# A change to a kernel

A Trainium2 kernel in raw Bass. Each change is traced through the code before it is run; then its result is given, and at the end why.

## The inputs

From the reference program:

~~~python
D_MODEL = 1024
BATCH = 1
SEQ = 512
DEPTH = 1
CHUNK = 64
EPS = 1e-6
MLA_HEADS = 8
MLA_Q_RANK = 384
MLA_KV_RANK = 256
MLA_NOPE = 64
MLA_ROPE = 32
MLA_V = 64
MLA_QK = MLA_NOPE + MLA_ROPE
ROPE_THETA = 10000.0
Q_BLOCK = 128
RWKV_HEADS = 8
RWKV_HEAD = 64
RWKV_DIM = RWKV_HEADS * RWKV_HEAD
W_LORA = 64
A_LORA = 64
G_LORA = 128
LN_X_EPS = 64e-5
MIX_WIDTH = MLA_HEADS * MLA_V + RWKV_DIM
MLA_COLS = MLA_Q_RANK + MLA_KV_RANK + MLA_ROPE
RWKV_COLS = 3 * RWKV_DIM + W_LORA + A_LORA + G_LORA
IN_COLS = MLA_COLS + RWKV_COLS
MLA_SPLITS = (MLA_Q_RANK, MLA_Q_RANK + MLA_KV_RANK)
RWKV_SPLITS = (RWKV_DIM, 2 * RWKV_DIM, 3 * RWKV_DIM, 3 * RWKV_DIM + W_LORA, 3 * RWKV_DIM + W_LORA + A_LORA)
PEER_HEADS = 8
N_KEYS = 128
N_EXPERTS = N_KEYS * N_KEYS
PEER_DQ = 256
PEER_DHALF = PEER_DQ // 2
PEER_TOPK = 16
TOK_BLOCK = 128
CONV_CH = D_MODEL // 2
CONV_K = 31
CONV_GROUPS = 8
POOL_CH = D_MODEL // 2
POOL_WINDOWS = (2, 4, 8, 16)
N_POOL_GROUPS = len(POOL_WINDOWS)
FFN_K = 3
def setup_inputs(seed=0):
    out = dict(first_inputs(seed))
    for name, value in second_inputs(seed + 1).items():
        if name != "x":
            out[name + "_2"] = value
    return out
def setup_inputs(seed=0):
    import zlib
    import numpy as np
    out = dict(_drawn_inputs(seed))
    spreads = {}
    factors = {'g_cq': 2.83,
     'g_qnorm': 2.874,
     'g_knorm': 3.053,
     'g_attn_out': 9.706,
     'w2': 2.963,
     'a0': 2.846,
     'ln_x_w': 14.013,
     'ln_x_b': 13.756,
     'g_ffn': 8.037,
     'b_ada_2': 8.0,
     'b_dw_a_2': 8.0,
     'ln_a_g_2': 200.0,
     'ln_a_b_2': 200.0,
     'pool_scale_2': 164.107,
     'ln1_b_2': 2.854,
     'b_dw_f_2': 27.502,
     'ln2_b_2': 2.831}
    for name, (base, spread) in spreads.items():
        noise = np.random.default_rng([zlib.crc32(name.encode()), seed]).standard_normal(out[name].shape)
        drawn = base * np.exp(spread * noise) if base else spread * noise
        out[name] = __import__('jax').numpy.asarray(drawn.astype(out[name].dtype))
    for name, factor in factors.items():
        out[name] = (out[name] * factor).astype(out[name].dtype)
    return out
~~~

## The kernel

This version passes the check below. Parts that the changes do not touch are left out, as marked.

~~~python
from contextlib import ExitStack
import numpy as np
import concourse.bass as bass
from concourse import mybir
ALU = mybir.AluOpType
ACT = mybir.ActivationFunctionType
F32 = mybir.dt.float32
I32 = mybir.dt.int32
U32 = mybir.dt.uint32
AX = mybir.AxisListType.X
P = 128
S = 512
NT = S // P
D = 1024
KD = D // P
# ... lines 16 to 30 left out
NK = 128
# ... lines 32 to 35 left out
def ring_slot(turn):
    return turn % 7 if turn < SEVEN else (turn - SEVEN) % RING
def ring_before(turn):
    if turn == SEVEN + 7:
        return None
    before = turn - (7 if turn < SEVEN + 7 else RING)
    return before if before >= 0 else None
def ring_uses(turn):
    before = ring_before(turn)
# ... lines 45 to 54 left out
GATES_AT = 124
HALF_FROM, MUL_AT, CONV_FROM = 32, 100, 112
def half_step_at(t, k):
    if t == 2 and k >= HALF_FROM:
        return k - HALF_FROM
    return k + P - HALF_FROM if t == 3 else None
def conv_step_at(t, k):
    c = k - CONV_FROM if t == 2 else k + P - CONV_FROM if t == 3 else -1
    return c if 0 <= c < 4 * CONV_K else None
CH = 4096
NWR = 3
JOBS = [
    ("hT", 4, 4), ("pm", 4, 4), ("cT", 3, 2), ("q", 4, 4), ("kv", 4, 4), ("qkT", 14, 8),
# ... lines 68 to 75 stand in the diff
_a = _d = 0
for _name, _na, _nd in JOBS:
    FIRST_A[_name], FIRST_D[_name] = _a, _d
    _a, _d = _a + _na, _d + _nd
PR_EARLY, PR_IN_ATT = 6, 12
def pr_after(u):
    m = PR_EARLY + (u - 2) // 3
    return m if (u - 2) % 3 == 0 and PR_EARLY <= m < PR_IN_ATT else None
def unit_job(u):
    return FIRST_A["att"] + u + sum(pr_after(v) is not None for v in range(u))
def pr_job(m):
    if m < PR_EARLY:
        return FIRST_A["qkT"] + m
    return FIRST_A["att"] + 4 * (m - PR_EARLY) + 3 if m < PR_IN_ATT else FIRST_A["pr"] + m - PR_IN_ATT
def chain_a(c):
    return FIRST_A["chain"] + 3 * c + (0, 2, 4, 5)[c]
def ada_job(i):
    if i >= 10:
        return chain_a(i - 10) + 3
    return FIRST_A["ada1"] + 2 * (i - 1) if i > 0 else FIRST_A["ada0"]
SCORE_AT = 104
def query_steps(k):
    return range(min(5 * k // 4, P), min(5 * (k + 1) // 4, P))
# ... lines 99 to 105 stand in the diff
        at[name] = (n, n + w)
        n += w
    return at, n
CONST, NCONST = _cols([("ident", P), ("ones", P), ("sel", P), ("lowrow", P), ("negrow", P),
                       ("level", LEVELS * P), ("strict", P), ("incl", P), ("heads", P), ("head2", 2),
                       ("invfreq", HALF), ("iota", TOPK), ("cnt", 4 * 16)])
VECS = [("g_mix", 8), ("mu", 14), ("g_cq", 3), ("g_ckv", 2), ("w0", 4), ("a0", 4), ("k_k", 4), ("k_a", 4),
        ("r_k", 4), ("c", 8), ("b_mod", 32), ("w_conv", 4 * CONV_K), ("b_conv", 4), ("ln_a_g", 4),
        ("ln_a_b", 4), ("pool_scale", 8), ("w_ff", 44 * 3), ("b_ff", 44)]
VEC, NVEC = _cols(VECS)
ROW1, NROW1 = _cols([("g_q", DQK), ("g_k", DQK), ("g_attn", RD), ("ln_x_w", RD), ("ln_x_b", RD)])
ROW2, NROW2 = _cols([("b_g1", D), ("b_g2", D), ("ln1_g", D), ("ln1_b", D), ("ln2_g", D), ("ln2_b", D)])
def constants():
# ... lines 119 to 142 left out
def build(nc, x, pos, cst, vec, row1, gffn, row2, w_in, w_uq, w_uk, w_uv, lora, w_o, w_pq, keys, uv,
          w_ada, w_in2, w_pw, w_pool, w_out, w_up, w_down, out):
    with ExitStack() as ctx:
        def sb(name, shape, dt=F32):
            return ctx.enter_context(nc.sbuf_tensor(name, shape, dt))
        X = sb("X", [P, NT, D])
        HN = sb("HN", [P, NT, D])
        HT = sb("HT", [P, KD, S])
# ... lines 151 to 165 left out
        def ar(a, n, *dims):
            v = AR[:, a:a + n]
            if len(dims) == 1:
                return v.rearrange("p (a b) -> p a b", a=dims[0])
            if len(dims) == 2:
                return v.rearrange("p (a b c) -> p a b c", a=dims[0], b=dims[1])
            return v
# ... lines 173 to 175 left out
        names = ["a_full", "a_free", "d_full", "d_free", "dve", "act",
                 "in_x", "in_const", "in_gffn", "in_row2", "out_done",
                 "xn", "xn2", "xn3", "xn4",
                 "cn", "qk_normed", "masked", "smax", "probs", "raw_used", "lora_in", "prt",
                 "kx_sq", "kr", "rkk", "rexp", "rhat",
                 "ct", "x1", "xp", "tmid", "state", "ycomb",
# ... lines 182 to 194 left out
        QK = ar(0, 6144).rearrange("p (t g d) -> p t g d", t=NT, g=2 * H)
        QKT = ar(6144, 8192, 2 * H)
        VA = ar(14336, 2048, NT)
        CT = ar(16384, 2560, 5)
        PM = ar(18944, 2688, NT)
        PB = ar(18944, 1024, 2)
        PT = ar(19968, 1024, 2)
        RT, KT, VT, LT = (ar(2048 * i, 2048, 4) for i in range(4))
        SG, CS, AT, KK, GT, E1, E2 = (ar(2048 * i, 2048, 4) for i in range(4, 11))
        RAW = ar(16384, 4 * 513, 4)
        RAWX = ar(20992, 3 * 513, 3)
        def raw_rows(m):
            return RAW[:, m % 7, :] if m % 7 < 4 else RAWX[:, m % 7 - 4, :]
        VTOK = HT[:, 0:4, :]
        KTOK, BTOK = SG, CS
        MT, CTL, XI, ZI = VT, LT, E1, E2
        XP = HT[:, 4:8, :]
        XTS = WR[:, 0, :].rearrange("p (q c n) -> p q c n", q=4, n=P)
        UR64 = HN[0:64, :, 512:1024]
        BY_HALF = [0, 2, 4, 6, 1, 3, 5, 7]
        def XT(h):
            a = 512 * BY_HALF.index(h)
            return WR[:, 0, a:a + 512]
        MATS = [ar(4096, 3072).rearrange("p (m h n) -> p m h n", m=3, h=H),
                ar(18432, 3072).rearrange("p (m h n) -> p m h n", m=3, h=H)]
        FS = [ar(4096 + 3072, 1024, 2), ar(18432 + 3072, 1024, 2)]
        UV = AR[:, 0:RING * 2048].rearrange("p (r n) -> p r n", r=RING)
        QPT0 = ar(18432, 2048, 16)
        QPT = [WR[:, 2, 0:2048].rearrange("p (m n) -> p m n", m=16), WR[:, 2, 2048:4096].rearrange("p (m n) -> p m n", m=16), ar(18432, 2048, 16)]
        ADAROW = [HN[:, i % 2 if i < 10 else 2, 512:1024] for i in range(12)]
        SS = [ar(20480, 2048), None, ar(20480, 2048), RW]
        def score(t, g):
            return HT[:, g // 2, P * (g % 2):P * (g % 2) + P] if t == 1 else SS[t][:, P * g:P * g + P]
        CAND = ar(16384, 2048)
        GF = C[:, CONST["lowrow"][0]:CONST["lowrow"][0] + D]
        ROWDIAG = CAND
        YAP1 = ar(18432, 4 * 286, 4)
        SGA1 = ar(19576, 1024, 4)
        CV1 = SGA1
        GA1 = ar(20600, 2048, 8)
        UP1 = HN[:, 0, :].rearrange("p (a b) -> p a b", a=4)
        GB1 = [HN[:, 1, :].rearrange("p (a b) -> p a b", a=4), HN[:, 2, :].rearrange("p (a b) -> p a b", a=4)]
        def y0(k):
            return HT[:, 4 + k // 2, P + P * (k % 2):2 * P + P * (k % 2)]
        def y0_half(i):
            return HT[:, 4 + 2 * i:6 + 2 * i, P:3 * P].rearrange("p a (b n) -> p a b n", b=2)
        def x0(k):
            return HT[:, 4 + k, 3 * P:4 * P] if k < 4 else HT[:, k, 0:P]
        SGA = ar(0, 2048, 4)
        PO = ar(0, 2048, 4)
        YAP = ar(2048, 4 * 542, 4)
        UP = ar(4216, 4 * 528, 4)
        CV = ar(6328, 2048, 4)
        GA = ar(8376, 4096, 8)
        GB = ar(12472, 4096, 8)
        R2 = ar(16600, NROW2)
        MG = HT
        EQ = VT
        FT = ar(0, NF * S, NF)
        HT4 = ar(11264, 4096, 8)
        UR = HN.rearrange("p a b -> p (a b)")[:, 0:4 * 514].rearrange("p (a b) -> p a b", a=4)
        UC = HT[:, 0:4, :]
# ... lines 257 to 263 left out
        st_a = small(64)
# ... lines 265 to 295 left out
        HOME = [WR[:, i, :] for i in range(NWR)] + [ar(4096 * i, 4096) for i in range(3)] + [ar(14336, 2048), WR[:, 2, 2048:4096], WR[:, 2, 0:2048]]
        SLOTS = []
        def col_chunk(w, c0, w_cols, chan, job, k=KD):
            chunks.append((k * w_cols, w[:, c0:c0 + w_cols].rearrange("(k p) n -> p k n", p=P), k, chan, job))
        col_chunk(w_in, 0, 512, "a", FIRST_A["pm"] + 3)
        col_chunk(w_in, 512, 160, "d", FIRST_D["pm"] + 3)
        col_chunk(w_uq, 0, 768, "d", FIRST_D["q"] + 3, 3)
        chunks.append((1024, w_uk.rearrange("(k p) n -> p k n", p=P), 2, "d", FIRST_D["kv"] + 3))
        chunks.append((1024, w_uv.rearrange("(k p) n -> p k n", p=P), 2, "d", FIRST_D["kv"] + 3))
        for i, w in enumerate((512, 512, 512, 256)):
            col_chunk(w_in, MLA_COLS + 512 * i, w, "a", pr_job(4 * i + 3) if i < 3 else FIRST_A["lora"] + 11)
        chunks.append((1024, lora, 1, "a", FIRST_A["lora"] + 11))
        SLOTS += [0, 1, 2, 0, 1, 2, 0, 1, 2, 7]
# ... lines 309 to 325 stand in the diff
            col_chunk(w_in2, 512 * i, 512, "a", half_job(4 * q + 3))
        for i, (ch, j) in zip(in2_order, in2_last):
            col_chunk(w_in2, 512 * i, 512, ch, (FIRST_A if ch == "a" else FIRST_D)["in2"] + j)
        chunks.append((1024, w_pool.rearrange("g p n -> p g n"), 4, "d", FIRST_D["yb"] + 7))
        chunks.append((4096, w_pw.rearrange("(k p) n -> p k n", p=P), 4, "d", FIRST_D["pw"] + 7))
        for i in range(2):
            col_chunk(w_out, 512 * i, 512, "d", FIRST_D["wout"] + 8 + i)
        for i in range(11):
            col_chunk(w_up, 512 * i, 512, "a", FIRST_A["up"] + 4 * i + 3)
        for i in range(6):
            k = min(4, NF - 4 * i)
            chunks.append((k * D, w_down[512 * i:512 * i + k * P, :].rearrange("(k p) n -> p k n", p=P), k, "down", i))
        SLOTS += [i % NWR for i in range(len(chunks) - len(SLOTS))]
        EARLIER = [[j for j in range(i) if SLOTS[j] == SLOTS[i]] for i in range(len(chunks))]
        s_down = ctx.enter_context(nc.semaphore("down_chunk"))
        CNUM = {}
        at = 0
        for nm, cnt in (("pm", 2), ("uq", 1), ("uk", 1), ("uv", 1), ("pr", 4), ("lora", 1), ("ada", 12),
                        ("wo", 2), ("pq", 4), ("keys", 1), ("pq1", 1), ("keys2", 1), ("pq3", 1), ("pq0", 1), ("in2a", 7), ("in2", 7), ("pool", 1), ("pw", 1), ("wout", 2), ("up", 11),
                        ("down", 6)):
            CNUM[nm] = at
            at += cnt
        assert at == len(chunks)
        def chunk(pe, number, k=None):
            cols, _, kk, _, _ = chunks[number]
            pe.wait_ge(w_sem[SLOTS[number]], 16 * (len(EARLIER[number]) + 1))
            return HOME[SLOTS[number]][:, 0:cols].rearrange("p (k n) -> p k n", k=k or kk)
        block = ctx.enter_context(nc.Block())
        @block.sync
        def _(sp):
            for t in range(NT):
                sp.dma_start(X[:, t, :], x[P * t:P * t + P, :]).then_inc(s["in_x"], 16)
            sp.dma_start(C[:, :], cst).then_inc(s["in_const"], 16)
            sp.dma_start(V[:, :], vec).then_inc(s["in_const"], 16)
            sp.dma_start(RW[:, 0:NROW1], row1).then_inc(s["in_const"], 16)
            sp.dma_start(posi[:, :], pos).then_inc(s["in_const"], 16)
            def load(i):
                cols, src, k, _, _ = chunks[i]
                if EARLIER[i]:
                    _, _, _, chan, job = chunks[EARLIER[i][-1]]
                    if chan == "down":
                        sp.wait_ge(s_down, job + 1)
                    else:
                        sp.wait_ge(s[chan + "_full"], job + 1)
                elif SLOTS[i] == 8:
                    sp.wait_ge(s["a_full"], FIRST_A["s"] + 4)
                elif SLOTS[i] == 7:
                    sp.wait_ge(s["a_full"], pr_job(3) + 1)
                elif SLOTS[i] in (3, 6):
                    sp.wait_ge(s["a_full"], chain_a(3) + 3)
                elif SLOTS[i] > 3:
                    sp.wait_ge(s["a_full"], chain_a(2) + 3)
                dst = HOME[SLOTS[i]][:, 0:cols]
                if len(src.shape) == 3:
                    dst = dst.rearrange("p (k n) -> p k n", k=k)
                sp.dma_start(dst, src).then_inc(w_sem[SLOTS[i]], 16)
            for i in range(len(chunks)):
                load(i)
                if i == CNUM["ada"] + 11:
                    sp.wait_ge(s["ct"], 4 * (LEVELS - 2))
                    sp.dma_start(GF, gffn).then_inc(s["in_gffn"], 16)
                if i == CNUM["wout"]:
                    sp.wait_ge(s["row2free"], 1)
                    sp.wait_ge(s["moved"], 4)
                    sp.wait_ge(s["pooled"], 4)
                    sp.dma_start(R2, row2).then_inc(s["in_row2"], 16)
            for t in range(NT):
                for half in range(2):
                    sp.wait_ge(s["fin"], 2 * t + half + 1)
                    sl = slice(512 * half, 512 * half + 512)
                    sp.dma_start(out[P * t:P * t + P, sl], X[:, t, sl]).then_inc(s["out_done"], 16)
            sp.wait_ge(s["out_done"], 32 * NT)
        @block.tensor
        def _(pe):
            cnt = {"a": 0, "d": 0}
            def bank(chan):
                j = cnt[chan]
# ... lines 403 to 418 left out
            def turn_block(ready, t, chans):
                pe.wait_ge(s[ready], t + 1)
                for i in range(2):
                    transposes(chans[i], [HN[:, t, P * k:P * k + P] for k in range(4 * i, 4 * i + 4)])
            def turn(ready, count=1):
                for k in range(KD):
                    if k == 0:
                        pe.wait_ge(s[ready], NT * count)
                    transposes("ad"[k % 2], [HN[:, t, P * k:P * k + P] for t in range(NT)])
            pe.wait_ge(s["in_const"], 64)
            turn("xn")
            pe.wait_ge(s["a_free"], FIRST_A["pm"])
            pe.wait_ge(s["d_free"], FIRST_D["pm"])
            w0_, w1_ = chunk(pe, 0), chunk(pe, 1)
            for t in range(NT):
                product("a", [(HT[:, k, P * t:P * t + P], w0_[:, k, :]) for k in range(KD)])
            for t in range(NT):
                product("d", [(HT[:, k, P * t:P * t + P], w1_[:, k, :]) for k in range(KD)], 160)
            pe.wait_ge(s["cn"], NT)
            for g in range(5):
                transposes("ad"[g % 2], [PM[:, t, P * g:P * g + P] for t in range(NT)])
            pe.wait_ge(s["a_free"], FIRST_A["q"])
            pe.wait_ge(s["d_free"], FIRST_D["q"])
            uq = chunk(pe, CNUM["uq"])
            for t in range(NT):
                for half in range(2):
                    product("ad"[half], [(CT[:, k, P * t:P * t + P], uq[:, k, 384 * half:384 * half + 384])
                                         for k in range(3)], 384)
            uk, uvw = chunk(pe, CNUM["uk"]), chunk(pe, CNUM["uv"])
# ... lines 448 to 450 left out
            def projection(m):
                w = chunk(pe, CNUM["pr"] + m // 4)
                product("a", [(w[:, k, P * (m % 4):P * (m % 4) + P], HT[:, k, :]) for k in range(KD)])
# ... lines 454 to 456 left out
            for g in range(2 * H):
                transposes("ad"[g % 2], [QK[:, t, g, :] for t in range(NT)], P, DQK)
            pe.wait_ge(s["a_free"], FIRST_A["att"])
            pe.wait_ge(s["d_free"], FIRST_D["att"])
            pe.wait_ge(s["masked"], 2 * H)
            units = [(t, h) for t in range(NT) for h in range(H)]
            for u in range(len(units) + 2):
# ... lines 464 to 473 left out
                if u >= 2:
                    t, h = units[u - 2]
                    pe.wait_ge(s["d_free"], FIRST_D["att"] + (1 if u == 2 else 2 * (u - 2)))
# ... lines 477 to 482 left out
            def modulation_rows(i):
                w = chunk(pe, CNUM["ada"] + i)
# ... lines 485 to 504 left out
            lw = chunk(pe, CNUM["lora"], 1)[:, 0, :]
# ... lines 506 to 546 left out
            fa, fz, fd = FIRST_A["inv"], FIRST_A["invz"], FIRST_D["invz"]
            pe.wait_ge(s["a_free"], fa)
            pe.wait_ge(s["d_free"], FIRST_D["inv"])
# ... lines 550 to 592 left out
            fd = FIRST_D["chain"]
# ... lines 594 to 613 left out
            for c in range(NT):
# ... lines 615 to 618 left out
                if c == NT - 1:
                    turn_block("ycomb", 0, "ad")
# ... lines 621 to 654 left out
            pe.wait_ge(s["a_free"], FIRST_A["x0"])
            pe.wait_ge(s["d_free"], FIRST_D["wo0"])
            w = [chunk(pe, CNUM["wo"] + half) for half in range(2)]
            for half in range(2):
                product("d", [(y0(k), w[half][:, k, :]) for k in range(KD)])
            turn_block("xn2", 0, "ad")
            pe.wait_ge(s["a_free"], FIRST_A["pq0"])
            pe.wait_ge(s["d_free"], FIRST_D["yT"])
            for m in range(16):
                wq = chunk(pe, CNUM["pq"] + m // 4)
                product("a", [(wq[:, k, P * (m % 4):P * (m % 4) + P], x0(k)) for k in range(KD)], P)
            def scores(q, g4):
                b = bank("a")
                for i in range(4):
                    g = 4 * g4 + i
                    ins = nc.tensor.matmul(b[:, P * i:P * i + P], q[:, g, :], kw[:, g, :], start=True, stop=True)
                full("a", ins)
            kw = chunk(pe, CNUM["keys"], 16)
            pe.wait_ge(s["a_free"], FIRST_A["s0"])
            for g4 in range(4):
                scores(QPT0, g4)
            for t in range(1, NT):
                if t == 1:
                    pe.wait_ge(s["ycomb"], NT)
# ... lines 679 to 692 stand in the diff
                wq = chunk(pe, CNUM["pq1"] if m // 4 == 1 else CNUM["pq"] + m // 4)
                product("a", [(wq[:, k, P * (m % 4):P * (m % 4) + P], HT[:, k, P:2 * P]) for k in range(KD)], P)
            def query_step(c):
                m, k = PQ_THIRD[c // KD], c % KD
                wq = chunk(pe, (CNUM["pq0"], CNUM["pq1"], CNUM["pq"] + 2, CNUM["pq3"])[m // 4])
                if k == 0:
                    b_pq[0] = bank("a")
                ins = nc.tensor.matmul(b_pq[0][:, 0:2 * P], wq[:, k, P * (m % 4):P * (m % 4) + P], HT[:, k, 2 * P:S],
                                       start=(k == 0), stop=(k == KD - 1))
                if k == KD - 1:
                    full("a", ins)
            b_half = [None]
            def half_step(c):
                m, k = c // KD, c % KD
                w = chunk(pe, CNUM["in2a"] + m // 4)
                if c == 0:
                    pe.wait_ge(s["a_free"], half_job(0))
                if k == 0:
                    b_half[0] = bank("a")
                ins = nc.tensor.matmul(b_half[0][:, 0:2 * P], w[:, k, P * (m % 4):P * (m % 4) + P], HT[:, k, 0:2 * P],
                                       start=(k == 0), stop=(k == KD - 1))
                if k == KD - 1:
                    full("a", ins)
            for j in range(16):
                query(j)
# ... lines 718 to 723 stand in the diff
                    if k == TURN_AT and t > 0:
                        turn_block("xn3", t - 1, "aa")
                    if k == ROWS_AT and t == NT - 1:
                        pe.wait_ge(s["rowdiag"], 8)
                        for i in range(4):
                            product("a", [(cc("ones"), ROWDIAG[:, 512 * i:512 * i + 512])])
                    j = ring_slot(NSEL * t + k)
                    pe.wait_ge(s["diag"], NSEL * t + k + 1)
                    for half in range(2):
                        ins = nc.tensor.matmul(acc[half], DG[:, j, :], UV[:, j, D + 512 * half:D + 512 * half + 512],
                                               start=(k == 0), stop=(k == NSEL - 1))
                        if k == NSEL - 1:
                            full("d", ins)
# ... lines 737 to 740 left out
                    if t == 0:
                        for c in query_steps(k):
                            query_step(c)
                        if SCORE_AT <= k < SCORE_AT + 8:
                            if k == SCORE_AT:
                                kw = chunk(pe, CNUM["keys2"], 16)
                                pe.wait_ge(s["a_free"], FIRST_A["s2"])
# ... lines 748 to 750 left out
            w = chunk(pe, CNUM["in2"])
            first = [bank("a") for m in range(4)]
            for m in range(4):
                for k in range(KD):
                    nc.tensor.matmul(first[m][:, 0:P], w[:, k, P * m:P * m + P], HT[:, k, 2 * P:3 * P],
                                     start=(k == 0), stop=(k == KD - 1))
            turn_block("xn3", NT - 1, "dd")
            pe.wait_ge(s["d_free"], FIRST_D["in2"])
            for m in range(4):
                for k in range(KD):
                    ins = nc.tensor.matmul(first[m][:, P:2 * P], w[:, k, P * m:P * m + P], HT[:, k, S - P:S],
                                           start=(k == 0), stop=(k == KD - 1))
                full("a", ins)
            for i in range(1, 7):
                w = chunk(pe, CNUM["in2"] + i)
                for m in range(4):
# ... lines 767 to 769 left out
                    product("d" if i == 1 else "a",
                            [(w[:, k, P * m:P * m + P], HT[:, k, 2 * P:S]) for k in range(KD)], 2 * P)
            pe.wait_ge(s["convsq"], 4)
            product("d", [(cc("ones"), HN[:, q, 0:512]) for q in range(4)])
            w = chunk(pe, CNUM["pool"])
# ... lines 775 to 778 left out
            w = chunk(pe, CNUM["pw"])
# ... lines 780 to 782 left out
            w = [chunk(pe, CNUM["wout"] + half) for half in range(2)]
            for t in range(NT):
                for half in range(2):
                    product("d", [(MG[:, k, P * t:P * t + P], w[half][:, k, :]) for k in range(KD)])
                if t >= 1:
                    turn_block("xn4", t - 1, "ad")
            pe.wait_ge(s["a_free"], FIRST_A["up"])
            pe.wait_ge(s["d_free"], FIRST_D["up"] - 2)
            w = chunk(pe, CNUM["up"])
# ... lines 792 to 796 left out
            turn_block("xn4", NT - 1, "dd")
            pe.wait_ge(s["d_free"], FIRST_D["up"])
# ... lines 799 to 803 left out
            for i in range(1, 11):
                w = chunk(pe, CNUM["up"] + i)
# ... lines 806 to 808 left out
            def down(w, i, kk, t, half):
# ... lines 810 to 813 left out
                if k == NF - 1:
                    full("ad"[half], ins)
            for i in range(3):
                w = chunk(pe, CNUM["down"] + i)
# ... lines 818 to 825 left out
            for t in range(NT):
                for half in (1, 0):
                    for i in range(3, 6):
                        if t == 0 and half == 1:
                            w[i - 3] = chunk(pe, CNUM["down"] + i)
# ... lines 831 to 833 left out
        def _(act):
# ... lines 835 to 845 left out
            def turned_block(dst, t, k0, scale=None, bias=None):
                b = take()
                if scale is None:
                    tell(nc.scalar.copy(dst[:, k0:k0 + 4, P * t:P * t + P],
                                        b.rearrange("p (k n) -> p k n", k=4)), "a_free")
                    return
                for i in range(4):
                    k = k0 + i
                    tell(A(dst[:, k, P * t:P * t + P], b[:, P * i:P * i + P], ACT.Identity, scale=scale(k),
                           bias=bias(k)), "a_free" if i == 3 else "act")
            def roots(*tiles):
                for v in tiles:
                    act.wait_ge(s["var"], n["rstd"] + 1)
                    tell(A(v, v, ACT.Sqrt), "rstd")
            def ffv(t):
                return ffst[:, 14 * t + 13:14 * t + 14]
            roots(st_a[:, 0:4])
            act.wait_ge(s["in_const"], 64)
            tell(A(csil2, vv("c"), ACT.Silu), "csil")
            turned(HT, lambda k: vv("g_mix", k))
# ... lines 866 to 871 left out
            roots(st_a[:, 8:16])
# ... lines 873 to 886 left out
            for t in range(NT):
                roots(st_a[:, 16:32])
# ... lines 889 to 894 left out
            for t in range(NT):
                for h in range(H):
# ... lines 897 to 899 left out
                    if u >= 2:
                        act.wait_ge(s["d_full"], FIRST_D["att"] + (1 if u == 2 else 2 * u - 4))
# ... lines 902 to 904 left out
                    tell(nc.scalar.copy(st_a[:, 63:64], rsum[:, u:u + 1]), "a_free")
# ... lines 906 to 925 left out
            roots(rsum)
# ... lines 927 to 933 left out
            act.wait_ge(s["d_full"], FIRST_D["tok"])
            tell(A(E2[:, :, :], CS[:, :, :], ACT.Exp, scale=KAPPA), "rexp")
            act.wait_ge(s["Lm"], 3)
            act.wait_ge(s["d_full"], FIRST_D["tok"] + 4)
# ... lines 938 to 948 left out
            for lev in range(1, LEVELS):
                rows = slice(0, P) if lev < LEVELS - 1 else slice(64, P)
                for q in range(4):
                    b = take()
                    if lev > 1:
                        act.wait_ge(s["d_full"], FIRST_D["invz"] + 8 * (lev - 2) + 2 * q + 2)
                    tell(nc.scalar.copy(ZI[rows, q, :], b[rows, :]), "a_free")
                if lev in (2, 3):
                    roots(cosb[:, 32 * (lev - 2):32 * (lev - 2) + 16])
            for c in range(NT):
# ... lines 959 to 962 left out
                for i, dst in enumerate((FS[c % 2][:, 0, :], FS[c % 2][:, 1, :], HN[:, c, 512:1024])):
                    if c == NT - 1 and i == 1:
                        roots(st_a[:, 16:24])
                    tell(nc.scalar.copy(dst, take()), "a_free")
                if c < 2:
                    modulation(10 + c, 11 + c)
                if c in (1, 2):
                    roots(st_a[:, 16:24])
            roots(st_a[:, 0:1])
            tell(nc.scalar.copy(HT[:, 4:8, 3 * P:4 * P], take().rearrange("p (k n) -> p k n", k=4)), "a_free")
            roots(st_a[:, 16:24])
            for m in range(16):
                tell(nc.scalar.copy(QPT0[:, m, :], take()[:, 0:P]), "a_free")
            for g4 in range(4):
# ... lines 977 to 987 stand in the diff
                    tell(nc.scalar.copy(HT[:, 2 * g4:2 * g4 + 2, 0:2 * P], b.rearrange("p (k n) -> p k n", k=2)), "a_free")
                else:
                    tell(nc.scalar.copy(SS[t][:, 512 * g4:512 * g4 + 512], b), "a_free")
            def query_both(j):
                b = take()
                for t in (2, 3):
                    ins = nc.scalar.copy(QPT[t - 1][:, PQ_THIRD[j], :], b[:, P * (t - 2):P * (t - 1)])
                    tell(ins, "a_free" if t == 3 else "act")
            for j in range(16):
                tell(nc.scalar.copy(QPT[0][:, PQ_SECOND[j], :], take()[:, 0:P]), "a_free")
            for g4 in range(4):
                scores(1, g4)
            def gate_exp(t):
                act.wait_ge(s["topk"], t + 1)
                tell(A(GATE[:, t % 2, :], GATE[:, t % 2, :], ACT.Exp), "geluv")
            def turned_both(t):
                for k0 in (0, 4):
                    turned_block(HT, t, k0, lambda k: modc[:, 8 + k:9 + k], lambda k: modc[:, k:k + 1])
            def half_copy(b):
                q, m = divmod(b, 4)
                dst = (SGA1[:, m, :], YAP1[:, m, 30:286], UP1[:, m, :], GA1[:, m, :], GA1[:, 4 + m, :],
                       GB1[0][:, m, :], GB1[1][:, m, :])[q]
                tell(nc.scalar.copy(dst, take()[:, 0:2 * P]), "a_free")
                if b == 3:
# ... lines 1012 to 1017 stand in the diff
                    turn_ = NSEL * t + k
                    if t > 0 and k == NORM_AT[1] - 1:
                        roots(ffv(t - 1))
                    if t > 0 and k == TURN_AT + 2:
                        turned_both(t - 1)
                    if t + 1 < NT and k == EXP_AT:
                        gate_exp(t + 1)
                    if t == NT - 1 and k == ROWS_AT + 4:
                        for i in range(4):
                            tell(nc.scalar.copy(RW[:, 512 * i:512 * i + 512], take()), "a_free")
                    if k == 0:
                        act.wait_ge(s["gates"], t + 1)
                    act.wait_ge(s["dots"], turn_ + 1)
# ... lines 1031 to 1046 left out
            roots(ffv(NT - 1))
            act.wait_ge(s["d_full"], FIRST_D["acc"] + 8)
# ... lines 1049 to 1063 left out
            roots(HN[:, 0, 512:1024])
# ... lines 1065 to 1067 left out
            for t in range(NT):
                if t >= 1:
                    turned_block(HT4, t - 1, 0, lambda k: modc[:, 24 + k:25 + k], lambda k: modc[:, 16 + k:17 + k])
                roots(ffv(t), ffv(t))
# ... lines 1072 to 1084 left out
            for t in range(NT):
                tell(nc.scalar.copy(HN[:, t, 0:512], take()), "a_free")
                roots(ffv(t))
        @block.vector
        def _(dve):
# ... lines 1090 to 1109 left out
            def turned_block(dst, t, scale=None, bias=None):
                b = take()
                if scale is None:
                    tell(nc.vector.tensor_copy(dst[:, 4:8, P * t:P * t + P],
                                               b.rearrange("p (k n) -> p k n", k=4)), "d_free")
                    return
                for k in range(4, 8):
                    tell(ts(dst[:, k, P * t:P * t + P], b[:, P * (k - 4):P * (k - 4) + P], scale(k), bias(k),
                            ALU.mult, ALU.add), "d_free" if k == 7 else "dve")
# ... lines 1119 to 1126 left out
                        tell(nc.vector.tensor_copy(dst[:, k, :], b), "d_free")
            def rms_rows(ready):
                for t in range(NT):
                    link(ttr(HN[:, t, :], X[:, t, :], X[:, t, :], 1.0, 0.0, ALU.mult, ALU.add, st_a[:, t:t + 1]))
                rstd(st_a[:, 0:NT], 1.0 / D, EPS)
                for t in range(NT):
                    tell(ts(HN[:, t, :], X[:, t, :], st_a[:, t:t + 1], None, ALU.mult), ready)
            def rms_row(ready, t, gain):
                link(ttr(HN[:, t, :], X[:, t, :], X[:, t, :], 1.0, 0.0, ALU.mult, ALU.add, st_a[:, t:t + 1]))
                rstd(st_a[:, t:t + 1], 1.0 / D, EPS)
                tell(stt(HN[:, t, :], X[:, t, :], st_a[:, t:t + 1], gain, ALU.mult, ALU.mult), ready)
# ... lines 1138 to 1160 left out
            turned(HT, lambda k: vv("g_mix", k))
            for t in range(NT):
                tell(nc.vector.tensor_copy(PM[:, t, 512:672], take()[:, 0:160]), "d_free")
# ... lines 1164 to 1167 left out
            dve.wait_ge(s["d_full"], FIRST_D["pm"])
            st = st_a[:, 8:16]
# ... lines 1170 to 1189 left out
                tell(nc.vector.tensor_copy(VA[:, t, :], take()), "d_free")
# ... lines 1191 to 1197 left out
            for t in range(NT):
                st = st_a[:, 16:32]
# ... lines 1200 to 1218 left out
                tell(nc.vector.tensor_copy(QKT[0:DQK, g, :], take()[0:DQK, :]), "d_free")
# ... lines 1220 to 1229 left out
            for u in range(len(units) + 2):
# ... lines 1231 to 1237 left out
                if 1 <= u <= len(units):
                    t, h = units[u - 1]
                    b = take()
                    if u >= 3:
                        dve.wait_ge(s["d_full"], FIRST_D["att"] + 2 * (u - 3) + 3)
                    tell(nc.vector.tensor_copy(PT[:, (u - 1) % 2, 0:P * (t + 1)], b[:, 0:P * (t + 1)]), "d_free")
                if u >= 2:
# ... lines 1245 to 1247 left out
                    link(nc.vector.reciprocal(st_a[:, 32:33], rsum[:, u - 2:u - 1]))
                    link(ts(HN[:, t, 64 * h:64 * h + 64], b[:, 0:64], st_a[:, 32:33], None, ALU.mult), "d_free")
# ... lines 1250 to 1263 left out
            omk = st_a[:, 40:44]
# ... lines 1265 to 1277 left out
            tell(nc.vector.tensor_copy(bon[:, :], b[:, 0:32]), "d_free")
# ... lines 1279 to 1287 left out
            md = st_a[:, 44:60].rearrange("p (m c) -> p m c", m=4)
# ... lines 1289 to 1299 left out
                tell(nc.vector.tensor_copy(VTOK[:, t, :], take()), "d_free")
# ... lines 1301 to 1361 left out
                tell(nc.vector.tensor_copy(BTOK[:, t, :], take()), "d_free")
# ... lines 1363 to 1385 left out
                tell(nc.vector.tensor_copy(XTS[0:64, q, :, 64:128], blocks(b[0:64, :])), "d_free")
# ... lines 1387 to 1392 left out
            def output_norm(t):
# ... lines 1394 to 1398 left out
                st = st_a[:, 16:24]
# ... lines 1400 to 1413 left out
                link(tt(y, y, GT[:, t, :], ALU.mult), "ycomb")
# ... lines 1415 to 1422 left out
            for c in range(NT):
# ... lines 1424 to 1436 left out
                            rows, at = slice(o, o + 64), P * pr + o
                            blk = new[rows, at:at + 64]
                            ins = stt(blk, b[rows, 64 * pr:64 * pr + 64], fdec[rows, 4 * pr + c:4 * pr + c + 1], blk,
                                      ALU.mult, ALU.add)
                            ins.then_inc(s["state"], 1)
                    n["state"] += 8
                    dve.wait_ge(s["state"], 8 * (c + 1))
                    tell(dve.nop(), "d_free")
                if c == 1:
                    output_norm(0)
                if c == 2:
                    b = take()
                    tell(nc.vector.tensor_copy(y0_half(1), b.rearrange("p (a b n) -> p a b n", a=2, b=2)), "d_free")
# ... lines 1450 to 1460 stand in the diff
            output_norm(3)
            for t in range(1, NT):
                turned_block(HT, t)
            def top_sixteen(part, vals, idx, src, first, last):
                for g in range(first, last):
                    sg_ = src(g)
                    lo, hi = slice(16 * g, 16 * g + 8), slice(16 * g + 8, 16 * g + 16)
                    if part == 0:
                        tell(nc.vector.max(vals[:, lo], sg_), "dve")
                    elif part == 1:
                        tell(nc.vector.max_index(idx[:, lo], vals[:, lo], sg_), "dve")
                    elif part == 2:
                        tell(nc.vector.match_replace(sg_, vals[:, lo], sg_, -3e38), "dve")
# ... lines 1474 to 1477 left out
            def select(t, step):
# ... lines 1479 to 1484 left out
                if step == 0:
                    dve.wait_ge(s["a_free"], (FIRST_A["s0"] + 4, FIRST_A["s"] + 4, FIRST_A["s2"] + 4, FIRST_A["s2"] + 8)[t])
                if step < 10:
                    top_sixteen(step % 5, s1v, i1u, lambda g: score(t, g), 8 * (step // 5), 8 * (step // 5) + 8)
                elif step < 12:
                    for h in range(4 * (step - 10), 4 * (step - 10) + 4):
                        tell(tt(c4[:, h, :, :], halves[:, h, 0, :].unsqueeze(2).broadcast_to([P, TOPK, TOPK]),
                                halves[:, h, 1, :].unsqueeze(1).broadcast_to([P, TOPK, TOPK]), ALU.add), "dve")
                elif step < 22:
                    i = step - 12
                    top_sixteen(i % 5, tpv, tpu, lambda g: CAND[:, 256 * g:256 * g + 256], 4 * (i // 5), 4 * (i // 5) + 4)
                elif step == 22:
# ... lines 1497 to 1505 left out
                elif step < 32:
                    q, i = divmod(step - 23, 4) if step < 31 else (1, 4)
# ... lines 1508 to 1539 left out
            def layer_step(step, t):
# ... lines 1541 to 1543 left out
                if step == 0:
                    for i in range(2):
                        tell(nc.vector.bn_stats(st[:, 6 * i:6 * i + 6], src[:, 512 * i:512 * i + 512]), "dve")
                    link()
                    link(nc.vector.bn_aggr(st[:, 12:14], st[:, 0:12]))
                    link(ts(root[:, 16:17], v_, 1.0, LN_EPS, ALU.mult, ALU.add))
                    tell(nc.vector.tensor_copy(v_, root[:, 16:17]), "var")
                elif step == 1:
                    dve.wait_ge(s["rstd"], n["var"])
                    r_, w_ = root[:, 0:1], root[:, 16:17]
                    link(nc.vector.reciprocal(r_, v_))
                    link(tt(w_, w_, r_, ALU.mult))
                    link(stt(w_, w_, -0.5, r_, ALU.mult, ALU.mult))
                    link(stt(v_, w_, 1.5, r_, ALU.add, ALU.mult))
                else:
# ... lines 1559 to 1574 stand in the diff
                    xs = X[:, t, 512 * half:512 * half + 512]
                    link(tt(xs, xs, b, ALU.add), "d_free")
            for t in range(NT):
                for k in range(NSEL):
                    j = ring_slot(NSEL * t + k)
                    turn_ = NSEL * t + k
                    if t > 0 and k == ADD_AT:
                        added(t - 1)
                    if t > 0 and k in NORM_AT:
                        layer_step(NORM_AT.index(k), t - 1)
                    if t == NT - 1 and DIAG_AT <= k < DIAG_AT + 32 and k % 4 == 0:
                        for i in (2 * ((k - DIAG_AT) // 4), 2 * ((k - DIAG_AT) // 4) + 1):
                            col = 16 + i if i < 8 else 32 + i
                            ins = ts(ROWDIAG[:, P * i:P * i + P], ident, modr[:, col:col + 1], None, ALU.mult)
                        ins.then_inc(s["rowdiag"], 1)
                    if t + 1 < NT and k in SELECT_AT:
                        select(t + 1, SELECT_AT.index(k))
# ... lines 1592 to 1616 left out
                    ttr(UV[:, j, 0:D], UV[:, j, 0:D], HN[:, t, :], 1.0, 0.0, ALU.mult, ALU.add,
# ... lines 1618 to 1620 left out
            for k0 in (0, 4):
                b = take()
                for k in range(k0, k0 + 4):
                    tell(ts(HT[:, k, S - P:S], b[:, P * (k - k0):P * (k - k0) + P], modc[:, 8 + k:9 + k], modc[:, k:k + 1],
# ... lines 1625 to 1672 left out
            for t in range(NT + 1):
                if t < NT:
# ... lines 1675 to 1680 left out
                    if t >= 1:
                        turned_block(HT4, t - 1, lambda k: modc[:, 24 + k:25 + k], lambda k: modc[:, 16 + k:17 + k])
# ... lines 1683 to 1729 left out
                    link(stt(X[:, t, sl], X[:, t, sl], st[:, 13:14], r2("ln2_b")[:, sl], ALU.mult, ALU.add), "fin")
        @block.gpsimd
        def _(pool):
            pool.wait_ge(s["in_const"], 64)
            pool.wait_ge(s["xn"], NT)
            which = ident[DQK:DQK + NT, DQK:DQK + NT].unsqueeze(2).broadcast_to([NT, NT, P])
            for g in range(2 * H):
                row = cc("lowrow" if g < H else "negrow")[DQK:DQK + NT, :].unsqueeze(1).broadcast_to([NT, NT, P])
                nc.gpsimd.tensor_tensor(QKT[DQK:DQK + NT, g, :].rearrange("p (t n) -> p t n", t=NT), which, row,
                                        ALU.mult).then_inc(s["masked"], 1)
            for t in range(NT):
                pool.wait_ge(s["idx"], t + 1)
                for i in range(NSEL):
                    turn = NSEL * t + i
                    if turn < 4:
                        pool.wait_ge(s["a_full"], FIRST_A["pq"] + 4 * (turn // 2) + 4)
                    if turn == SEVEN + 7:
                        pool.wait_ge(s["a_full"], FIRST_A["s"] + 4)
                    if ring_before(turn) is not None:
                        pool.wait_ge(s["uv_used"], ring_before(turn) + 1)
                    nc.gpsimd.indirect_dma_start(
                        UV[:, ring_slot(turn), :], None, uv,
                        bass.IndirectOffsetOnAxis(ap=IDX[:, t % 2, i:i + 1], axis=0),
                    ).then_inc(uv_full[ring_slot(turn)], 16)
            def joined(ins, name="pooling"):
                tell(ins, name)
                pool.wait_ge(s[name], n[name])
            tt_, ts_ = nc.gpsimd.tensor_tensor, nc.gpsimd.tensor_scalar
            pool.wait_ge(s["a_free"], FIRST_A["in2"] + 8)
            pool.wait_ge(s["d_free"], FIRST_D["in2"] + 4)
            pool.wait_ge(s["moved"], 2)
            pool.wait_ge(s["bufs"], 1)
            for m, w in enumerate(POOL):
                u = UP[:, m, :]
                src = u
                step = 1
                bufs_ = [ar(16600, 528), ar(17128, 528)]
                i = 0
                while step < w:
                    dst = bufs_[i % 2]
                    if 2 * step < w:
                        joined(nc.gpsimd.memset(dst[:, 0:16], 0.0))
                    joined(tt_(dst[:, 16:528], src[:, 16:528], src[:, 16 - step:528 - step], ALU.add))
                    src = dst
                    step *= 2
# ... lines 1775 to 1779 left out
def kernel(**inputs):
# ... lines 1781 to 1790 left out
    b_ada = f("b_ada_2")[0].reshape(6, D)
# ... lines 1792 to 1800 left out
    keys = f("sub_keys")[0].transpose(3, 0, 1, 2).reshape(P, 16 * NK)
    uv = _np.concatenate([f("expert_u")[0], f("expert_v")[0]], 1)
    w_up = f("w_up_2")[0].reshape(D, 2, NF, P).transpose(0, 2, 1, 3).reshape(D, 2 * D_FF)
    arrays = {
        "x": f("x")[0], "pos": _np.ascontiguousarray(f("positions")[0].reshape(NT, P).T), "cst": constants(),
        "vec": vec, "row1": rows(f("g_qnorm"), f("g_knorm"), f("g_attn_out"), f("ln_x_w"), f("ln_x_b")),
        "gffn": rows(f("g_ffn")),
        "row2": rows(b_ada[2], b_ada[5], f("ln1_g_2"), f("ln1_b_2"), f("ln2_g_2"), f("ln2_b_2")),
        "w_in": f("w_in")[0], "w_uq": f("w_uq")[0], "w_uk": f("w_uk")[0], "w_uv": f("w_uv")[0], "lora": lora,
        "w_o": f("w_o")[0], "w_pq": f("w_pq")[0], "keys": keys, "uv": uv, "w_ada": f("w_ada_2")[0],
# ... lines 1811 to 1817 left out
    out = nc.dram_tensor("out_0", (S, D), F32, kind="ExternalOutput").ap()
    build(nc, *args, out)
    r = _run(nc, [arrays], core_ids=[0])
    return r.results[0]["out_0"].reshape(1, S, D)
~~~

## The check

Each version is built for the chip and then run in the instruction-level simulator with its race detector on. The run must end, and the outputs must be finite and agree with the reference within bounds. A version can fail by a data race, a semaphore race, a deadlock, NaN or inf, wrong values, a read of memory that it has not written, or a refusal by the build. The simulator fills memory that was never written with NaN and refuses most reads of bytes that still belong to an earlier tile.

## Change 1, to the kernel above

~~~diff
--- before.py
+++ after.py
@@ -68,8 +68,8 @@
     ("att", 38, 64), ("pr", 2, 0), ("ada0", 1, 0), ("lora", 12, 0), ("ada1", 19, 0), ("kn", 0, 5), ("bonus", 0, 1),
     ("tok", 0, 4),
     ("inv", 8, 4), ("tok2", 4, 4), ("invz", 24, 44), ("chain", 17, 28),
-    ("wo0", 0, 2), ("x0", 1, 1), ("pq0", 16, 0), ("s0", 4, 0), ("yT", 3, 3), ("wo", 3, 9),
-    ("pq", 16, 0), ("s", 4, 0), ("pq2", 16, 0), ("s2", 8, 0), ("acc", 38, 10), ("in2", 24, 4), ("ln", 0, 2), ("yb", 0, 8),
+    ("wo0", 0, 2), ("x0", 1, 1), ("pq0", 16, 0), ("s0", 4, 0), ("yT", 3, 3), ("wo", 1, 9),
+    ("pq", 16, 0), ("s", 4, 0), ("xt", 2, 0), ("pq2", 16, 0), ("s2", 8, 0), ("acc", 38, 10), ("in2", 24, 4), ("ln", 0, 2), ("yb", 0, 8),
     ("pw", 0, 8), ("wout", 3, 13), ("up", 44, 0), ("down", 4, 4), ("end", 0, 0),
 ]
 FIRST_A, FIRST_D = {}, {}
@@ -99,7 +99,7 @@
 PQ_SECOND = [12, 13, 14, 15, 0, 1, 2, 3, 4, 5, 6, 7, 8, 9, 10, 11]
 def half_job(b):
     return FIRST_A["acc"] + 4 + b + (2 if b >= 15 else 0) + (4 if b >= 22 else 0)
-PQ_THIRD = [4, 5, 6, 7, 8, 9, 10, 11, 12, 13, 14, 15, 0, 1, 2, 3]
+PQ_THIRD = [8, 9, 10, 11, 4, 5, 6, 7, 12, 13, 14, 15, 0, 1, 2, 3]
 def _cols(items):
     at, n = {}, 0
     for name, w in items:
@@ -309,17 +309,17 @@
         for i in range(12):
             col_chunk(w_ada, 512 * i, 512, "a", chain_a(3) + 2 if i == 9 else ada_job(i))
         SLOTS += [i % 3 for i in range(12)]
-        col_chunk(w_o, 0, 512, "d", FIRST_D["wo"] + 6)
+        col_chunk(w_o, 0, 512, "d", FIRST_D["wo"] + 5)
         col_chunk(w_o, 512, 512, "a", FIRST_A["s2"] + 7)
         SLOTS += [1, 2]
         for i in range(4):
-            col_chunk(w_pq, 512 * i, 512, "a", FIRST_A["pq2"] + 7 if i == 2 else FIRST_A["pq"] + 15)
+            col_chunk(w_pq, 512 * i, 512, "a", FIRST_A["pq2"] + 3 if i == 2 else FIRST_A["pq"] + 15)
         chunks.append((2048, keys, 1, "a", FIRST_A["s"] + 3))
-        col_chunk(w_pq, 512, 512, "a", FIRST_A["pq2"] + 3)
+        col_chunk(w_pq, 512, 512, "a", FIRST_A["pq2"] + 7)
         chunks.append((2048, keys, 1, "a", FIRST_A["s2"] + 7))
         col_chunk(w_pq, 1536, 512, "a", FIRST_A["pq2"] + 11)
         col_chunk(w_pq, 0, 512, "a", FIRST_A["pq2"] + 15)
-        SLOTS += [4, 5, 0, 3, 6, 1, 8, 1, 0]
+        SLOTS += [4, 5, 0, 3, 6, 1, 8, 0, 1]
         in2_order = [1, 0, 2, 3, 4, 5, 6]
         in2_last = [("a", 3), ("d", 3), ("a", 7), ("a", 11), ("a", 15), ("a", 19), ("a", 23)]
         for q, i in enumerate(in2_order):
@@ -679,14 +679,14 @@
                 turn_block("ycomb", t, "ad")
             pe.wait_ge(s["a_free"], FIRST_A["wo"])
             pe.wait_ge(s["d_free"], FIRST_D["wo"])
-            for t in range(1, NT):
+            def output_rows(t):
                 for half in range(2):
                     product("d", [(HT[:, k, P * t:P * t + P], w[half][:, k, :]) for k in range(KD)])
-                if t >= 2:
-                    turn_block("xn2", t - 1, "ad")
-            turn_block("xn2", NT - 1, "ad")
+            output_rows(1)
+            output_rows(2)
+            turn_block("xn2", 1, "ad")
             pe.wait_ge(s["a_free"], FIRST_A["pq"])
-            pe.wait_ge(s["d_free"], FIRST_D["acc"])
+            pe.wait_ge(s["d_free"], FIRST_D["wo"] + 5)
             b_pq = [None]
             def query(j):
                 m = PQ_SECOND[j]
@@ -718,6 +718,11 @@
             pe.wait_ge(s["a_free"], FIRST_A["s"])
             for g4 in range(4):
                 scores(QPT[0], g4)
+            output_rows(3)
+            for t in (2, 3):
+                turn_block("xn2", t, "ad")
+            pe.wait_ge(s["a_free"], FIRST_A["pq2"])
+            pe.wait_ge(s["d_free"], FIRST_D["acc"])
             for t in range(NT):
                 acc = [bank("d"), bank("d")]
                 for k in range(NSEL):
@@ -977,11 +982,8 @@
                 tell(nc.scalar.copy(SS[0][:, 512 * g4:512 * g4 + 512], take()), "a_free")
             for t in range(1, NT):
                 turned_block(HT, t, 0)
-            for t in range(1, NT + 1):
-                if t < NT:
-                    roots(st_a[:, t:t + 1])
-                if t >= 2:
-                    turned_block(HT, t - 1, 0)
+            roots(st_a[:, 1:2])
+            turned_block(HT, 1, 0)
             def scores(t, g4):
                 b = take()
                 if t == 1:
@@ -1012,6 +1014,10 @@
                     act.wait_ge(s["a_free"], half_job(3) + 1)
                     tell(A(SGA1, SGA1, ACT.Sigmoid), "siga")
             gate_exp(0)
+            for t in (2, 3):
+                roots(st_a[:, t:t + 1])
+            for t in (2, 3):
+                turned_block(HT, t, 0)
             for t in range(NT):
                 for k in range(NSEL):
                     j = ring_slot(NSEL * t + k)
@@ -1450,11 +1456,13 @@
                     output_norm(1)
             output_norm(2)
             dve.wait_ge(s["in_gffn"], 16)
-            def projected(t):
+            def output_added(t):
                 for half in range(2):
                     b = take()
                     xs = X[:, t, 512 * half:512 * half + 512]
                     link(tt(xs, xs, b, ALU.add), "d_free")
+            def projected(t):
+                output_added(t)
                 rms_row("xn2", t, GF)
             projected(0)
             tell(nc.vector.tensor_copy(HT[:, 4:8, 0:P], take().rearrange("p (k n) -> p k n", k=4)), "d_free")
@@ -1559,16 +1567,21 @@
                     tell(ts(HN[:, t, :], src, st[:, 12:13], v_, ALU.subtract, ALU.mult), "xn3")
             for step in range(STEPS):
                 select(0, step)
-                if step in (5, 9, 13):
-                    projected(1 + (5, 9, 13).index(step))
-                if step in (9, 13, 15):
-                    turned_block(HT, 1 + (9, 13, 15).index(step))
+                if step == 5:
+                    projected(1)
+                if step == 10:
+                    output_added(2)
+                    turned_block(HT, 1)
             dve.wait_ge(s["a_free"], FIRST_A["ada1"] + 23)
             for o in (0, 16):
                 src_ = modr[:, 24 * o // 16:24 * o // 16 + 16]
                 link(tt(modc[:, o:o + 16], src_, vv("b_mod")[:, o:o + 16], ALU.add))
                 link(ts(modc[:, o + 8:o + 16], modc[:, o + 8:o + 16], 1.0, None, ALU.add))
             gates(0)
+            rms_row("xn2", 2, GF)
+            projected(3)
+            for t in (2, 3):
+                turned_block(HT, t)
             def added(t):
                 for half in range(2):
                     b = take()
~~~

### Trace

1. The diff, hunk by hunk.
- JOBS: `("wo", 3, 9)` becomes `("wo", 1, 9)`, and `("xt", 2, 0)` enters between "s" and "pq2". It moves FIRST_A of "pq" and "s".
- PQ_THIRD: the order of third-pass query groups, groups 1 and 2 swapped.
- Chunks: last-use jobs of w_o half 0 (`FIRST_D["wo"] + 5`), pq+2 and pq1. The last two SLOTS become 0, 1.
- PE: `output_rows(t)`. Rows 1 and 2 and turn 1 stay before the queries, and the wait falls to `FIRST_D["wo"] + 5`. Rows 3 and turns 2 and 3 go after `scores(QPT[0], g4)`, followed by waits on "pq2" and "acc".
- ACT: roots and turned blocks for t = 2, 3 move after `gate_exp(0)`.
- DVE: `output_added` is split out, and projected / turned_block calls are re-placed around the select steps and `gates(0)`.

2. Job counts. Channel a, "wo": `turn_block("xn2", 1, "ad")` gives one job. "pq" is 16, "s" is 4, and the two later turns give the 2 of "xt". The old total was 3+16+4 and the new one is 1+16+4+2, so FIRST_A["pq2"] and everything later keep their values. Channel d: rows 1 are jobs 0, 1; rows 2 are 2, 3; turn 1 is 4; rows 3 are 5, 6; turns 2 and 3 are 7, 8. That makes nine, so the totals close.

3. Consumer order on d. DVE at step 5 runs projected(1), taking jobs 0, 1. At step 10 `output_added(2)` takes 2, 3 and `turned_block(HT, 1)` takes 4. After `gates(0)`, projected(3) takes 5, 6 and the two turned blocks take 7, 8. This matches PE order. ACT takes a-job 0 of "wo" after `roots(st_a[:, 1:2])`, then the 16 queries, the four scores, then two turned blocks after `gate_exp(0)`. This agrees too.

4. Can PE reach the first query? It waits a_free for "pq", which needs ACT's turn of block 1. That needs xn2 at 2 and the root of st_a column 1, both served by `projected(1)` at step 5. It waits `d_free` at wo+5, which DVE reaches at step 10. Select steps 0 to 10 need `a_free` at `FIRST_A["s0"] + 4`, which ACT posts earlier as it copies out PE's s0 scores. Nothing here depends on a query, so PE reaches `for j in range(16): query(j)`.

5. Slot of each query's weights. PQ_SECOND is 12..15, 0..3, 4..7, 8..11.
- j = 0..3: m//4 = 3, chunk pq+3, slot 3.
- j = 4..7: m//4 = 0, chunk pq, slot 4.
- j = 8..11: m//4 = 1, and `chunk(pe, CNUM["pq1"] if m // 4 == 1 ...)` picks pq1. SLOTS for pq, pq+1, pq+2, pq+3, keys, pq1, keys2, pq3, pq0 are 4, 5, 0, 3, 6, 1, 8, 0, 1, so pq1 is in slot 1.
- j = 12..15: pq+2, slot 0.

6. What lets pq1 be loaded into slot 1? The w_o chunks have `SLOTS += [1, 2]`, so the last earlier tenant of slot 1 is w_o half 0, with channel d and job `FIRST_D["wo"] + 5`. `load` then issues `sp.wait_ge(s[chan + "_full"], job + 1)`, which is d_full >= FIRST_D["wo"] + 6. By step 2 the sixth d job of "wo" is row block 3, half 0.

7. Where does PE post that job? Only in `output_rows(3)`, which the diff puts after the queries and after `scores(QPT[0], g4)`. When PE stands at j = 8, it has posted d jobs 0 to 4, so d_full is at FIRST_D["wo"] + 5. The chunk call waits `w_sem[1]` at 16 * (len(EARLIER)+1), a count that includes pq1's own DMA. SP will not issue that DMA until d_full rises by one more, and PE issues in order and cannot go on to `output_rows(3)`. PE waits on SP's load and SP waits on PE's later job: a cycle. The body of `full` is left out, but the load waits all use job + 1 as the count after job, so one increment per job is fixed by them.

8. Could another path satisfy it? w_sem[1] is incremented only by loads into slot 1, and the next after pq1 is pq0, later in SP's own order. d_full comes from PE's d jobs alone in the printed lines. The old order had rows 3 before the queries, so the old wait at wo+7 was met before query 8. The moved block removes that. The cycle does not depend on timing.

9. Slot 2, under the same move. `QPT[0]` is `WR[:, 2, 0:2048]`, and w_o half 1 fills all of `WR[:, 2, :]`. ACT copies the queries there before row block 3 has read w[1] for k = 0..3. Those products would then use query data as weights. keys2 in slot 8 is the same bytes, and its DMA could run beside the half 1 matmuls: once d_full reaches wo+6 and a_full reaches s+4, nothing orders it after half 1. These would be wrong values and a race, but both lie in `output_rows(3)`, past the stall.

10. Is a race possible before the stall? ACT's writes of QPT[0] for j = 0..7 follow a_full of those queries. PE had finished rows 1 and 2 before them, since matmuls complete in program order (the Trainium skill, "TensorE: Matmul & The Clock Gate"). ACT and DVE write HT columns P:2P for block 1 only after turn_block 1's jobs are full, and those follow output_rows(1) and (2). The HT columns 3P:S that rows 3 need are untouched. The ring gathers for turns 0 and 1 wait a_full at pq+4, after slot 3's last query; turns 2 and 3 wait pq+8, after slot 4's. None is unordered.

11. The rest. PQ_THIRD uses pq+2 first (third-pass jobs 0 to 3), then pq1 (4 to 7), matching the last-use jobs pq2+3 and pq2+7. pq3 in slot 0 waits for pq+2, and pq0 in slot 1 for pq1, which fits. None of it is reached.

12. Weighing. The stall at query 8 is certain on every schedule and comes before the overwritten w_o half 1 and the keys2 race. The forecast is a deadlock: PE waiting on w_sem[1], SP on d_full at FIRST_D["wo"] + 6, then ACT, DVE and GpSimd behind them.

Verdict before the run: it deadlocks (chance of passing: 2 in 100).

### Result

The version deadlocked.

~~~text
DeadlockException: Deadlock detected!
simulate(): machine quiescent with 29 timeline(s) still parked — deadlock:
  core 0 I-118: parked on SemWait { wait: SyncWait { sync_type: semaphore, id: 102, ant_name: Some("d_full"), wait_mode: sem_ge_imm, wait_value: Some(192), wait_reg: None }, receive_overhead_ns: 0 }
  core 0 I-13621: parked on SemWait { wait: SyncWait { sync_type: semaphore, id: 137, ant_name: Some("geluv"), wait_mode: sem_ge_imm, wait_value: Some(1), wait_reg: None }, receive_overhead_ns: 7 }
  core 0 I-17371: parked on SemWait { wait: SyncWait { sync_type: semaphore, id: 100, ant_name: Some("a_full"), wait_mode: sem_ge_imm, wait_value: Some(203), wait_reg: None }, receive_overhead_ns: 8 }
[cut]
~~~

## Trying a fix

Step 7 found it. `FIRST_D["wo"]` is 186, so SP's `d_full` at 192 is pq1's load waiting for row block 3, half 0. The `geluv` and `a_full` 203 (`FIRST_A["s"] + 4`) waits likely follow. Rows 3 must precede the queries, which also cures step 9.

~~~diff
--- before.py
+++ after.py
@@ -686,4 +686,5 @@
             output_rows(2)
             turn_block("xn2", 1, "ad")
+            output_rows(3)
             pe.wait_ge(s["a_free"], FIRST_A["pq"])
             pe.wait_ge(s["d_free"], FIRST_D["wo"] + 5)
@@ -719,5 +720,4 @@
             for g4 in range(4):
                 scores(QPT[0], g4)
-            output_rows(3)
             for t in (2, 3):
                 turn_block("xn2", t, "ad")
~~~

Rows 3 stay d jobs 5 and 6, so both job totals, `FIRST_D["wo"] + 5` as last use and the consumer order hold. PE posts them before query 0, SP can load pq1, and both w_o halves are read before queries fill `QPT[0]`. Turns 2 and 3 stay late. The left-out `bank` must let jobs 5 and 6 stay full until after `gates(0)`, which likely holds. A fault hidden in the later root or scratch order is the main risk. Chance of passing: 85 in 100.

The patched version gave wrong values.

~~~text
output 0 (1, 512, 1024): relative error 2.874e-01 (under 2e-2 is asked for); farthest at (0, 374, 697): -3.3441731929779053 for 0.9476450085639954
~~~

### A second try, on top of the first

The deadlock is gone, and another fault that it hid now shows. Token 374 lies in block 2. Change 1 moved `rms_row("xn2", 2, GF)` and `projected(3)` past every select step and `gates(0)`; before it, the last read of `GF` came at step 13. `GF` is 1024 columns of `C` from "lowrow", over tables that are dead by then. A left-out line of a later select step or of `gates` likely reuses them as scratch, all on DVE, and blocks 2 and 3 get a wrong gain. Both rows must be normalised by step 13. Their roots now follow `gate_exp(0)`, which waits for `topk`, so that move alone would deadlock: ACT must take the roots first, after `scores(1, g4)`.

~~~diff
--- before.py
+++ after.py
@@ -1014,7 +1014,7 @@
                     act.wait_ge(s["a_free"], half_job(3) + 1)
                     tell(A(SGA1, SGA1, ACT.Sigmoid), "siga")
-            gate_exp(0)
             for t in (2, 3):
                 roots(st_a[:, t:t + 1])
+            gate_exp(0)
             for t in (2, 3):
                 turned_block(HT, t, 0)
@@ -1573,4 +1573,7 @@
                     output_added(2)
                     turned_block(HT, 1)
+                if step == 13:
+                    rms_row("xn2", 2, GF)
+                    projected(3)
             dve.wait_ge(s["a_free"], FIRST_A["ada1"] + 23)
             for o in (0, 16):
@@ -1579,6 +1582,4 @@
                 link(ts(modc[:, o + 8:o + 16], modc[:, o + 8:o + 16], 1.0, None, ALU.add))
             gates(0)
-            rms_row("xn2", 2, GF)
-            projected(3)
             for t in (2, 3):
                 turned_block(HT, t)
~~~

Both reads of `GF` return to step 13, where the passing kernel had its last one. DVE then waits there for ACT's roots, which follow the queries and scores; those need only `d_free` at `FIRST_D["wo"] + 5`, given at step 10, so no cycle forms. Root, job and `xn2` orders are unchanged, and turns 2 and 3 stay late. The scratch use itself is inferred; a clobber elsewhere would leave the values wrong. Chance of passing: 77 in 100.

The patched version passed the check.

The run confirms that both faults are gone; the patched version was not run on a chip. It cures them, but DVE's steps after 13 now wait for ACT's scores. That `GF` is overwritten was a guess at left-out lines, and no run tested the two moves apart. That the first move "alone would deadlock" also rests on left-out lines, since the line that posts `topk` is not printed. "must be normalised by step 13" is unproven. "Both reads of `GF` return": block 2's was at step 9. "need only `d_free`": queries also need `a_free` and weights.

## Why change 1 failed

The first rule comes from the code: a wait cannot be met by a later instruction of an engine that is itself blocked behind it. Before the change, all row products stood ahead of the queries. The semaphore waits are the program's own, so a chip would hang too (not run); the Trainium skill's page "Debugging Trainium Hangs" lists unsatisfiable waits as a cause.

The second fault is most likely one of order on one engine; the lines that would show it are left out. When a block of work moves later, its inputs must still hold and its outputs and scratch must not cover values still in use. Instructions in one engine's order can break this with every wait met. Before the change, rows 2 and 3 were normalised at steps 9 and 13, ahead of the later select steps and `gates(0)`.

The runs show that having both at step 13, with their roots ahead of `gate_exp(0)`, gives right values. They do not show which bytes were lost: it may be `GF` before it was read, a value that the scratch of the left-out `rstd` covered, or something else.

The trace in hindsight. The forecast was right. Steps 5 to 7 decided it, and they hold. Step 7 rested on the left-out body of `full`; that the wait for 192 stayed parked agrees with its one-increment count, which leaves `d_full` at 191. Step 10's "None is unordered" covers only the accesses it names. Step 9's fault was never reached; the patched version lacks it, because row block 3 is multiplied before the first query. The trace did not ask whether `rms_row` for block 2 and `projected(3)` could stand after `gates(0)`. The first try's run showed that curing the cycle alone left wrong values.

To carry over. When products are moved later on an engine's queue, recompute the job number that each freed weight slot waits for, and check that it is posted before the same engine first asks for the slot's next chunk. For every other block moved with them, check what the instructions it now follows write and still need.
